# A change to a kernel

A Trainium2 kernel in raw Bass. Each change is traced through the code before it is run; then its result is given, and at the end why.

## The inputs

From the reference program:

~~~python
D_MODEL = 1024
BATCH = 1
SEQ = 256
DEPTH = 1
R_HEADS = 8
R_HEAD_DIM = 64
R_WIDTH = R_HEADS * R_HEAD_DIM
DECAY_LORA = 64
ICLR_LORA = 64
GATE_LORA = 160
LNX_EPS = 64e-5
R_COLS = 3 * R_WIDTH + DECAY_LORA + ICLR_LORA + GATE_LORA
N_Q_HEADS = 8
N_KV_HEADS = 2
GQA = N_Q_HEADS // N_KV_HEADS
HEAD_DIM = 64
N_WIDTH = N_Q_HEADS * HEAD_DIM
KV_WIDTH = N_KV_HEADS * HEAD_DIM
N_COLS = N_WIDTH + 6 * KV_WIDTH + 3 * N_Q_HEADS
CMP_BLOCK = 32
CMP_STRIDE = 16
CMP_HIDDEN = 256
SEL_BLOCK = 64
SEL_TOPK = 16
WINDOW = 512
Q_BLOCK = 128
ROPE_THETA = 500000.0
ROT_DIM = HEAD_DIM // 4
IN_COLS = R_COLS + N_COLS
MIX_WIDTH = R_WIDTH + N_WIDTH
D_FF = ((8 * D_MODEL + 3 * 256 - 1) // (3 * 256)) * 256
NORM_EPS = 1e-6
MASK = -1e30
FORCE = 1e6
DEPTH_2 = 2
CTX_LEN = 256
GRID_W = 64
N_MOD = 9
D_FF_2 = 2816
EPS = 1e-6
NEG_INF = -1e30
NA_HEADS = 4
NA_WIN_H_MAX = 8
NA_WIN_W = 16
NA_QCB = 16
NA_KCB = 32
NA_WIDTH = NA_HEADS * HEAD_DIM
POOL_WINDOWS = (2, 4, 8, 16)
POOL_GROUPS = 4
def setup_inputs(seed=0):
    out = dict(first_inputs(seed))
    for name, value in second_inputs(seed + 1).items():
        if name != "x":
            out[name + "_2"] = value
    return out
def setup_inputs(seed=0):
    import zlib
    import numpy as np
    out = dict(_drawn_inputs(seed))
    spreads = {}
    factors = {'norm_mix': 3.406,
     'w2': 3.703,
     'a0': 3.51,
     'k_k': 3.157,
     'lnx_w': 6.706,
     'lnx_b': 8.0,
     'pe_k': 8.0,
     'bk1': 8.0,
     'pe_v': 2.952,
     'bv1': 8.0,
     'norm_ffn': 3.924,
     'na_rpb_2': 8.0,
     'q_norm_g_2': 8.0,
     'k_norm_g_2': 8.0}
    for name, (base, spread) in spreads.items():
        noise = np.random.default_rng([zlib.crc32(name.encode()), seed]).standard_normal(out[name].shape)
        drawn = base * np.exp(spread * noise) if base else spread * noise
        out[name] = __import__('jax').numpy.asarray(drawn.astype(out[name].dtype))
    for name, factor in factors.items():
        out[name] = (out[name] * factor).astype(out[name].dtype)
    return out
~~~

## The kernel

This version passes the check below. Parts that the changes do not touch are left out, as marked.

~~~python
from contextlib import ExitStack
import math
import numpy as np
import concourse.bass as bass
from concourse import mybir
F32 = mybir.dt.float32
F32R = mybir.dt.float32r
I32 = mybir.dt.int32
ALU = mybir.AluOpType
ACT = mybir.ActivationFunctionType
AX_X = mybir.AxisListType.X
P = 128
D = 1024
KT = D // P
S = 256
T2 = 2 * S
FF = 2816
FT = FF // P
FH = FT // 2
R_COLS, N_COLS = 1824, 1304
LAYERS = 2
N_MOD = 9
HD = 64
# ... lines 24 to 29 stand in the diff
CHUNK = 64
NCMP = 15
def const_layout():
    names = [("ident", P), ("ones", P), ("bd", P), ("rot1", P), ("rot2", P), ("ident64", CHUNK),
             ("m_su", CHUNK), ("m_u", CHUNK), ("m16", CHUNK), ("moff", CHUNK), ("m16t", CHUNK),
             ("scan0", S), ("freq", 1), ("causal", 2 * P), ("cmp_add", 2 * NCMP), ("cmp_ok", 2 * NCMP),
             ("na_mask", S), ("cos2", S), ("sin2", S), ("pool_inv", 2 * S), ("heads", 50), ("fold", 32)]
    at, n = {}, 0
    for name, w in names:
        at[name] = (n, w)
        n += w
    return at, n
def const_array():
    at, n = const_layout()
    c = np.zeros((P, n), np.float32)
    def put(name, a):
        o, w = at[name]
        c[:, o:o + w] = np.asarray(a, np.float32).reshape(P, w)
    p = np.arange(P)[:, None]
    f = np.arange(P)[None, :]
    put("ident", p == f)
    put("ones", np.full((P, P), 1.0 / D))
    put("heads", [[float(j % 10 == 2 * (j // 10) + (q >= HD)) for j in range(50)] for q in range(P)])
    put("bd", p // HD == f // HD)
    put("fold", p % 32 == f[:, 0:32])
    r1 = np.zeros((P, P))
    r2 = np.zeros((P, P))
    for h in (0, HD):
        for i in range(8):
            r1[h + i + 8, h + i] = -1.0
            r1[h + i, h + i + 8] = 1.0
        for q in (0, 32):
            for i in range(16):
                r2[h + q + i + 16, h + q + i] = -1.0
                r2[h + q + i, h + q + i + 16] = 1.0
    put("rot1", r1)
    put("rot2", r2)
    row, col = p % CHUNK, f[:, 0:CHUNK]
    same16 = row // 16 == col // 16
    put("ident64", row == col)
    put("m_su", row < col)
    put("m_u", row <= col)
    put("m16", same16 & (row < col))
    put("moff", (row < col) & ~same16)
    put("m16t", same16 & (col < row))
    t = np.arange(S)
    put("scan0", np.broadcast_to((t % CHUNK != 0), (P, S)))
    inv = np.power(np.float32(500000.0), -np.arange(8, dtype=np.float32) * np.float32(2.0) / np.float32(16))
    fr = np.zeros(P, np.float32)
    for h in (0, HD):
        fr[h:h + 8] = inv
        fr[h + 8:h + 16] = inv
    put("freq", fr)
    put("causal", np.concatenate([np.zeros((P, P)), np.where(f <= p, 0.0, NEG)], 1))
    n_ = np.arange(NCMP)
    ok = np.concatenate([(16 * n_ + 31)[None, :] <= (i * P + p) for i in range(2)], 1)
    put("cmp_ok", ok)
    put("cmp_add", np.where(ok, 0.0, NEG))
    qc = p % 64
    kc = (t % 64)[None, :]
    c0 = np.clip(qc - 8, 0, 48)
    put("na_mask", np.where((kc >= c0) & (kc < c0 + 16), 0.0, NEG))
    inv2 = np.float32(10000.0) ** (-np.arange(0, 32, 2, dtype=np.float32) / np.float32(32))
    ang = np.zeros((P, S), np.float32)
    for h in (0, HD):
        for i in range(16):
            ang[h + i] = ang[h + i + 16] = (t // 64).astype(np.float32) * inv2[i]
            ang[h + 32 + i] = ang[h + 48 + i] = (t % 64).astype(np.float32) * inv2[i]
    put("cos2", np.cos(ang))
    put("sin2", np.sin(ang))
    pin = np.zeros((P, 2, S))
    for g, w in enumerate((2, 4, 8, 16)):
        lo = np.clip(t - w // 2, 0, S)
        hi = np.clip(t - w // 2 + w, 0, S)
        pin[(g % 2) * 64:(g % 2) * 64 + 64, g // 2] = 1.0 / (hi - lo)
    put("pool_inv", pin)
    return c
def head_rows():
    r = np.zeros((10, 5 * P), np.float32)
    for t in range(5):
# ... lines 110 to 130 left out
def wait(eng, sem, v):
    if not isinstance(v, int) or v > 0:
        eng.wait_ge(sem, v)
def chunk_loop(eng, base, n, body, lead=0, unroll=False):
# ... lines 135 to 147 left out
BATCHES = [(0, 5, 3), (5, 7, 3), (12, 8, 6)]
# ... lines 149 to 155 left out
    def __init__(self, base, raw0, name, n, kt, mt, tokens, kind, first=0, tile0=0, ada=0, ada_at=(), inner=(0, 0)):
        self.base, self.name, self.n, self.kt, self.mt = base, name, n, kt, mt
# ... lines 158 to 174 left out
def plan():
    out = []
    n_ada = [EARLY]
    def add(name, n, kt, mt, tokens, kind, first=0, tile0=0, ada_at=(), ):
        base = out[-1].end if out else 0
# ... lines 180 to 182 left out
        out.append(Product(base, raw0, name, n, kt, mt, tokens, kind, first, tile0, n_ada[0], tuple(ada_at),
                           INNER.get(name, (0, 0)) if first == 0 else (0, 0)))
# ... lines 185 to 226 left out
    for pr in products:
# ... lines 228 to 236 left out
def program(nc, dram, out):
    ctx = ExitStack()
    cursor = [16512]
    def place(name, shape, dt, off=None):
        n = int(np.prod(shape[1:])) * 4
        if off is None:
# ... lines 243 to 287 left out
    psum = ctx.enter_context(nc.psum_tensor("ps", [P, 8, 512], F32))
    ps = [psum[:, i, :] for i in range(8)]
    def con(name, lo=0, hi=None):
        o, w = CAT[name]
        return consts[:, o + lo:o + (w if hi is None else hi)]
# ... lines 293 to 303 left out
    chunk_drained = sem("chunk_drained")
# ... lines 305 to 345 left out
    for pr in products:
# ... lines 347 to 362 left out
    def split_hi(act, c, at, slot, size):
        turn, b = at
        act.wait_ge(landed[b], 16 * (turn + 1))
        wait(act, chunk_mult, c - RING + 1)
        nc.scalar.activation(w_hi[slot][:, 0:size], raw[b][:, 0:size], ACT.Copy).then_inc(hi_ready, 1)
    def split_lo(dve, c, at, slot, size, cols=None, done=None):
        turn, b = at
        dve.wait_ge(hi_ready, c + 1)
        cols = slice(0, size) if cols is None else cols
        nc.vector.tensor_tensor(w_lo[slot][:, cols], raw[b][:, cols], w_hi[slot][:, cols].bitcast(F32),
                                ALU.subtract).then_inc(lo_ready if done is None else done, 1)
    def multiply(pe, pr, c, slot, banks, lhs, rhs, start=True, stop=True, before=None):
        pe.wait_ge(lo_ready, c + 1)
        wait(pe, chunk_drained, c - RING + 1)
        for m in range(pr.mt):
            for k in range(pr.kt):
                if before is not None:
# ... lines 380 to 412 left out
        to = 2 * a
# ... lines 414 to 419 left out
    def early_ada(pe, n=1):
        for _ in range(n):
            a = early[0]
            first, _, bk = next(b for b in reversed(BATCHES) if b[0] <= a)
# ... lines 424 to 432 left out
        pr = inners[l]
        multiply_ada(pe, pr.loaded(pr.inner[0], 0, pr.inner[1] - a), ps[6 + a // 2 % 2][:, S + a % 2 * 64:S + a % 2 * 64 + 64])
    def inner_drain(dve, l, o):
        pr = inners[l]
# ... lines 437 to 444 left out
    def pe_product(pe, pr):
# ... lines 446 to 453 left out
        if pr.norm is not None:
# ... lines 455 to 459 left out
            wait(pe, chunk_drained, pr.base)
# ... lines 461 to 496 left out
        def body(c, slot, k, r, before=None):
# ... lines 498 to 503 left out
        if pr.kind in ("down", "res"):
# ... lines 505 to 524 left out
    def staged(eng, pr, split, evac, chained, evac_ada=None, hi=False):
        head = 0
        if pr.norm is not None:
# ... lines 528 to 537 left out
        soon = pr.squares is not None and pr.tokens == S and pr.ahead is not None
        def body(c, slot, k, r):
            if head + k in pr.ada_at and evac_ada is not None:
# ... lines 541 to 550 left out
        if pr.n - 1 in pr.ada_at and evac_ada is not None:
            evac_ada(pr.ada(pr.n - 1))
        if pr.ahead is not None:
# ... lines 554 to 561 left out
    chained = {pr.base: (n > 0 and products[n - 1].ahead is pr) or pr.name == "w_out" for n, pr in enumerate(products)}
    def attend_key(pr):
        return "first" if pr.name == "w_out" else int(pr.name[-1])
    def act_product(act, pr):
# ... lines 566 to 568 left out
        def evac(c, slot, i):
            if pr.squares is not None:
                for m in range(pr.mt):
                    if m < pr.mt - 1 and isinstance(i, int) and i == pr.n - 1:
                        act.wait_ge(res_drained, ress.index(pr) + 1)
                    else:
                        act.wait_ge(chunk_drained, c + 1)
                    q = pr.mt * i + m
                    b = square_buffer(pr, slot, m)
                    wait(act, sq_added, added_before(pr.squares) + q - RING + 1)
# ... lines 579 to 607 left out
            act.wait_ge(chunk_drained, c + 1)
# ... lines 609 to 611 left out
        if pr.squares is not None and pr.tokens > S:
# ... lines 613 to 616 left out
        staged(act, pr, split, evac, chained[pr.base], hi=True)
    def add_square(dve, key, q, b, t):
        dve.wait_ge(sq_ready, KT * norm_serial(key) + q + 1)
        wait(dve, sq_added, added_before(key) + q)
        nc.vector.tensor_tensor(silu_g[:, 0:t], silu_g[:, 0:t], b[:, 0:t], ALU.add).then_inc(sq_added, 1)
    def dve_product(dve, pr, step, gate=None):
# ... lines 623 to 625 left out
        def evac(c, slot, i):
            if pr.kind == "gu":
                u = gu_before[pr.base] + i
                dve.wait_ge(silu_ready, u + 1)
                nc.vector.tensor_tensor(gu[slot][:, 0:t], ps[2 * slot + 1][:, 0:t], silu_g[:, 0:t],
                                        ALU.mult).then_inc(chunk_drained, 1)
# ... lines 632 to 637 left out
            for m in range(pr.mt):
# ... lines 639 to 660 left out
                elif gate is None:
# ... lines 662 to 668 left out
                if m < pr.mt - 1 and pr.squares is not None and isinstance(i, int) and i == pr.n - 1:
                    last.then_inc(res_drained, 1)
            last.then_inc(chunk_drained, 1)
# ... lines 672 to 679 left out
            if pr.squares is not None and not (isinstance(i, int) and i == pr.n - 1):
                for m in range(pr.mt):
                    add_square(dve, pr.squares, pr.mt * i + m, square_buffer(pr, slot, m), sq_cols(pr))
        if pr.kind == "proj2":
            second_steps(pr, split, evac, lambda i: dve_second(dve, int(pr.name[-1]), i, step))
            return
        if pr.squares is not None:
            nc.vector.memset(silu_g[:, 0:sq_cols(pr)], 0.0).then_inc(sq_cleared, 1)
            dve.wait_ge(sq_cleared, norm_serial(pr.squares) + 1)
        if pr.name == "w_out":
            dve.wait_ge(lo_ready, pr.base + 1)
        staged(dve, pr, split, evac, chained[pr.base], lambda a: stream_drain(dve, a))
    squared = {pr.squares: pr for pr in products if pr.squares is not None}
    ress = [pr for pr in products if pr.kind == "res"]
    projs = [pr for pr in products if pr.kind == "proj2"]
    def sq_cols(pr):
        return T2 if pr.squares == "0.0" else pr.tokens
    def summed_last(key):
        return 1 if key == "mix" else squared[key].mt
    def added_before(key):
        return sum(KT - summed_last(k) for k in list(norms)[:norm_serial(key)])
    def halves_before(key):
        return sum(norms[k][1] // S for k in list(norms)[:norm_serial(key)])
    def flat(ap):
        return ap.rearrange("p a b -> p (a b)")
    def rs_bank(w):
        return ps[6 + w][:, w * S:(w + 1) * S]
    def norm_serial(key, a=False):
        keys = a_norms if a else list(norms)
        return keys.index(key)
    def units_before(key):
        return sum(KT * len(halves(k)) for k in a_norms[:a_norms.index(key)])
    def gain(key, k, w):
        if "." not in key:
            name, i = {"mix": ("norm_mix", k), "ffn": ("norm_ffn", k), "final2": ("final_g", k)}[key]
            return vcol(name, i)
        if key == "0.0" and w == 0:
            return first_gain[:, k:k + 1]
        l, n = int(key[0]), int(key[2])
        return gmod[:, l, n, k, w:w + 1]
    def halves(key):
        t = norms[key][1]
        if "." not in key:
            return [(0, slice(0, t))]
        return [(w, slice(w * S, (w + 1) * S)) for w in range(t // S)]
    def shift(key, k, w):
        return mod[:, int(key[0]), 3 * int(key[2]) * KT + k, w:w + 1]
    feeds = {pr.norm: pr for pr in products if pr.norm is not None}
    def splits_left(key):
        pr = feeds.get(key)
        if pr is None:
            return []
        done = 2 if any(p.ahead is pr for p in products) else 0
        return [(pr.base + i, pr.loaded(i), (pr.base + i) % RING, pr.size) for i in range(done, RING)]
    def act_norm(act, key):
        n, t = norm_serial(key), norms[key][1]
        left = splits_left(key)
        if key == "mix":
            for k in range(KT):
                wait(act, sq_added, k - RING + 1)
                nc.scalar.activation(gu[k % RING][:, 0:S], h[:, k, 0:S], ACT.Square).then_inc(sq_ready, 1)
            c, at, slot, size = left[0]
            split_hi(act, c, at, slot, size)
        act.wait_ge(ms_ready, n + 1)
        nc.scalar.activation(sd[:, 0:t // P], ps[7][:, 0:t // P], ACT.Sqrt, bias=eps[:, 0:1]).then_inc(sd_ready, 1)
        if key == "0.0":
            act.wait_ge(first_rms, 1)
            nc.scalar.activation(sd[:, 4:6], sd[:, 6:8], ACT.Sqrt, bias=eps[:, 0:1]).then_inc(first_rms, 1)
        for c, at, slot, size in left[1:-1] if key == "mix" else left:
            split_hi(act, c, at, slot, size)
        if key.startswith("final"):
            return
        unit = units_before(key)
        for k in range(KT):
            for w, c in halves(key):
                unit += 1
                act.wait_ge(nrm_ready, unit)
                if "." in key:
                    nc.scalar.activation(a_hi[:, k, c], nrm[:, k, c], ACT.Identity,
                                         bias=shift(key, k, w)).then_inc(ahi_ready, 1)
                else:
                    nc.scalar.activation(a_hi[:, k, c], nrm[:, k, c], ACT.Copy).then_inc(ahi_ready, 1)
# ... lines 762 to 767 stand in the diff
        if key in alone:
            pr = alone[key]
            pe.wait_ge(ada_drained, pr.ada0)
            multiply_ada(pe, pr.loaded(pr.inner[0], 0, 1), ps[7][:, 64:128])
        def column(j, sq, start, stop):
            return nc.tensor.matmul(ps[7][:, j:j + 1], sq, mean, start=start, stop=stop, skip_group_check=True)
        def spread(b, j, cols):
            return nc.tensor.transpose(b[:, cols], sd[:, j:j + 1].to_broadcast([P, P]), con("ident"))
        if key == "0.0":
            pe.wait_ge(ctx_squared, 1)
            tiles = [(0, 0), (1, 1), (4, 2), (5, 3)]
            for j in range(2):
                column(2 + j, ctx_sq[:, j * P:(j + 1) * P], j == 0, True)
        else:
            tiles = [(j, j) for j in range(t // P)]
        pe.wait_ge(sq_added, added_before(key) + KT - summed_last(key))
        for j, x in tiles:
            column(j, silu_g[:, x * P:(x + 1) * P], j == 0 and key != "0.0", False)
        for m in range(summed_last(key)):
            pe.wait_ge(sq_ready, KT * (n + 1) - summed_last(key) + m + 1)
            b = gu[(KT - 1) % RING] if key == "mix" else square_buffer(squared[key], (squared[key].end - 1) % RING, m)
# ... lines 789 to 794 stand in the diff
            spread(ps[6], 1, slice(S + P, T2)).then_inc(turned_ready, 1)
            pe.wait_ge(first_rms, 3)
        for w in range(t // S):
# ... lines 798 to 803 stand in the diff
        if key == "mix":
            nc.vector.memset(silu_g[:, 0:t], 0.0).then_inc(sq_cleared, 1)
            dve.wait_ge(sq_cleared, 1)
            for k in range(KT - 1):
                add_square(dve, key, k, gu[k % RING], t)
        dve.wait_ge(sd_ready, n + 1)
        inverse = nc.vector.reciprocal(sd[:, 0:t // P], sd[:, 0:t // P])
        inverse.then_inc(inv_ready, 1)
        if key == "0.0":
            dve.wait_ge(inv_ready, n + 1)
            step(nc.vector.tensor_tensor(sd[:, 6:8], ps[7][:, 4:6], sd[:, 0:2], ALU.mult))
            nc.vector.tensor_tensor(sd[:, 6:8], sd[:, 6:8], sd[:, 0:2], ALU.mult).then_inc(first_rms, 1)
            dve.wait_ge(turned_ready, 1)
            nc.vector.tensor_copy(first_rs[:], ps[6][:, S:T2])
            dve.wait_ge(first_rms, 2)
            step(nc.vector.reciprocal(sd[:, 4:6], sd[:, 4:6]))
            nc.vector.tensor_tensor(sd[:, 4:6], sd[:, 4:6], sd[:, 0:2], ALU.mult).then_inc(first_rms, 1)
        if key.startswith("final"):
            dve.wait_ge(rs_ready, halves_before(key) + 1)
            for k in range(KT):
                nc.vector.scalar_tensor_tensor(h[:, k, 0:t], h[:, k, 0:t], gain(key, k, 0), rs_bank(0), ALU.mult,
                                               ALU.mult).then_inc(out_ready, 1)
            return
        serial, nh = units_before(key), len(halves(key))
        def lower(k):
            for w, c in halves(key):
                dve.wait_ge(ahi_ready, serial + nh * k + w + 1)
                if "." in key:
                    nc.vector.scalar_tensor_tensor(a_lo[:, k, c], nrm[:, k, c], shift(key, k, w),
                                                   a_hi[:, k, c].bitcast(F32), ALU.add,
                                                   ALU.subtract).then_inc(a_ready, 1)
                else:
                    nc.vector.tensor_tensor(a_lo[:, k, c], nrm[:, k, c], a_hi[:, k, c].bitcast(F32),
                                            ALU.subtract).then_inc(a_ready, 1)
        if key == "mix":
            split_lo(dve, *left[0], slice(0, CH // 2), head_lo)
        for k in range(KT):
            for w in range(t // S):
                if k == 0:
                    dve.wait_ge(rs_ready, halves_before(key) + w + 1)
                c = slice(w * S, (w + 1) * S)
                nc.vector.scalar_tensor_tensor(nrm[:, k, c], h[:, k, c], gain(key, k, w), rs_bank(w),
                                               ALU.mult, ALU.mult).then_inc(nrm_ready, 1)
            if key == "mix" and k == 0:
                split_lo(dve, *left[1], slice(0, CH // 2), head_lo)
            if nh == 2 or k == 0 and key != "mix":
                lower(k)
            elif k > 1 or key == "mix" and k:
                lower(k - 1)
            if key == "mix" and k in (1, 2):
                split_lo(dve, *left[k - 1], slice(CH // 2, CH), lo_ready)
            if k == HEAD_K:
                for c, at, slot, size in left[-1:]:
                    split_lo(dve, c, at, slot, size)
        if nh == 1:
            lower(KT - 1)
        if key in alone:
            drain_ada(dve, alone[key].ada0, 1, ps[7][:, 64:128])
        if key == "0.0":
            for k in range(KT):
                last = nc.vector.scalar_tensor_tensor(h[:, k, 0:S], h[:, k, 0:S], vcol("norm_final", k), first_rs[:],
                                                      ALU.mult, ALU.mult)
            step(last)
    def feed_direct(sp, d0, d1):
        for d in range(d0, d1):
            if d >= 2:
                sp.wait_ge(direct_mult, d // 2)
            sp.dma_start(direct[d % 2][:], dram["w_cmp"][d]).then_inc(direct_landed[d % 2], 16)
    def dve_mods(dve, step, l, ns):
        dve.wait_ge(ada_drained, ADA * l + 12 * (ns[-1] + 1))
        for n in ns:
            g = vcol("norm_g", (3 * l + n) * KT, KT).unsqueeze(2).to_broadcast([P, KT, 2])
            j = (3 * n + 1) * KT
            last = nc.vector.scalar_tensor_tensor(gmod[:, l, n], mod[:, l, j:j + KT, :], 1.0, g, ALU.add, ALU.mult)
            if l == 0 and n == 0:
                step(last)
                nc.vector.tensor_tensor(first_gain[:], gmod[:, 0, 0, :, 0], vcol("norm_final", 0, KT), ALU.mult)
        for i, j in enumerate((2, 8)):
            if 3 * ns[0] > j or j > 3 * ns[-1] + 2:
                continue
# ... lines 884 to 974 left out
    def dve_tables(dve, step):
# ... lines 976 to 978 left out
        step(nc.vector.tensor_scalar(cos1[:], cos1[:], con("freq"), None, ALU.mult))
# ... lines 980 to 1039 left out
    def pe_fold(pe, kv):
        pe.wait_ge(part_ready, kv + 1)
        for m in range(2):
            last = nc.tensor.matmul(cmp_bank(kv, m), rt[:, kv * S + m * P:kv * S + (m + 1) * P],
                                    con("fold", 0, 2 * NCMP), start=True, stop=True)
# ... lines 1045 to 1088 left out
    def head_columns(b, src):
        for i in range(2):
            for m in range(4):
                o = 8 * i + 2 * m
                last = nc.tensor.matmul(b[:, o:o + 2], src(m, i), con("bd")[:, 0:P:HD], start=i == 0 and m == 0,
                                        stop=True, skip_group_check=True)
        return last
    def head_spread(banks):
        for m in range(4):
            for i in range(2):
                for par in range(2):
                    o = 8 * i + 2 * m + par
                    last = nc.tensor.matmul(half_of(banks, m)[par * HD:(par + 1) * HD, i * P:(i + 1) * P],
                                            head_sd[:, o:o + 1].to_broadcast([P, HD]), con("ident"), start=True,
# ... lines 1103 to 1106 left out
    def pe_ahead(pe, k):
# ... lines 1108 to 1124 left out
        elif k == 11:
            pe.wait_ge(rw_dve, RD["kinv"])
            head_spread((6, 7)).then_inc(rw_pe, 1)
            pe.wait_ge(chunk_drained, 10)
            pe_cmp(pe, 0)
    def act_ahead(act, k, c):
        A = nc.scalar.activation
        if k == 1:
            act.wait_ge(chunk_drained, 1)
            A(th[0:HD, 0, :], p1[0:HD, 12, :], ACT.Tanh)
            A(th[:, 1, :], p1[:, 13, :], ACT.Sigmoid).then_inc(rw_act, 1)
        elif k == 3:
            act.wait_ge(chunk_drained, 3)
# ... lines 1138 to 1155 left out
    def dve_ahead(dve, k):
        V = nc.vector
        dve.wait_ge(chunk_drained, k + 1)
        if k == 5:
            dve.wait_ge(rw_act, RA["sigw"])
            for m in range(4):
                last = V.tensor_tensor_scan(cum[:, m, :], con("scan0"), sig[:, m, :], 0.0, ALU.mult, ALU.add)
# ... lines 1163 to 1180 left out
    def dve_rwkv(dve, step):
        V = nc.vector
        dve.wait_ge(chunk_drained, 13)
# ... lines 1184 to 1217 left out
        for i in range(2):
            dve.wait_ge(rw_pe, RP[f"gram1.{i}"])
            x1, x3 = bank_pair(4 * i), bank_pair(4 * i + 2)
            V.tensor_tensor(a16t[i][:], x3[:, :, 0, :], bc(con("m16t"), 8), ALU.mult).then_inc(rw_dve, 1)
            V.tensor_tensor(a16[i][:], x1[:, :, 0, :], bc(con("m16"), 8), ALU.mult).then_inc(rw_dve, 1)
            V.tensor_tensor(aoff[i][:], x1[:, :, 0, :], bc(con("moff"), 8), ALU.mult)
            V.tensor_tensor(rb[i][:], x1[:, :, 1, :], bc(con("m_u"), 8), ALU.mult).then_inc(rw_dve, 1)
            dve.wait_ge(rw_dve, RD[f"a16.{i}"])
            V.tensor_tensor(tinv[i][:], a16[i][:], bc(con("ident64"), 8), ALU.add).then_inc(rw_dve, 1)
        for i in range(2):
            dve.wait_ge(rw_pe, RP[f"gram2.{i}"])
            x2 = bank_pair(4 * i + 2)
            V.tensor_tensor(ak[i][:], x2[:, :, 0, :], bc(con("m_su"), 8), ALU.mult)
            V.tensor_tensor(rk[i][:], x2[:, :, 1, :], bc(con("m_u"), 8), ALU.mult).then_inc(rw_dve, 1)
# ... lines 1232 to 1296 left out
    def pe_mean(pe):
        for m in range(2):
            last = nc.tensor.matmul(ps[YB[m]][:], con("bd"), flat(r_t[:, 2 * m:2 * m + 2, :]), start=True, stop=True)
# ... lines 1300 to 1307 left out
    def act_rwkv(act):
        A = nc.scalar.activation
        act.wait_ge(chunk_drained, 13)
# ... lines 1311 to 1343 left out
    def pe_rwkv(pe):
        M = nc.tensor.matmul
        T = nc.tensor.transpose
        ident = con("ident")
        pe.wait_ge(chunk_drained, 11)
# ... lines 1349 to 1357 left out
        for m in range(2):
            last = M(ps[6 + m][:], con("bd"), flat(kr[:, 2 * m:2 * m + 2, :]), start=True, stop=True)
# ... lines 1360 to 1366 left out
        for src in (v_t, ar[:, :, 0, :], kk[:], aa):
            for i in range(2):
# ... lines 1369 to 1375 left out
                for m in range(4):
                    last = T(ps[TOKB[e % 3]][:, m * P:(m + 1) * P], src[:, m, i * P:(i + 1) * P], ident)
# ... lines 1378 to 1434 left out
        for i in range(2):
            pe.wait_ge(rw_dve, RD[f"td.{i}"])
            eight("tdt", i, 2, of(tinv, i), lambda j, rows: con("ident64")[rows, :])
# ... lines 1438 to 1533 left out
    def jobs_first():
        out_ = []
        for m in range(4):
            for i in range(2):
# ... lines 1538 to 1544 left out
                j.mask = con("causal", P if i == 0 else 0)
# ... lines 1546 to 1594 left out
    def pe_attend(pe, key):
        _, jobs, j0 = stage_of[key]
        if key != "first":
            pe_second_end(pe, key)
        def scores(j, x):
            wait(pe, at_exp, j - 1)
# ... lines 1601 to 1604 left out
        def turn(j, x):
            for par in range(2):
                pe.wait_ge(at_norm, 2 * j + par + 1)
                wait(pe, at_pt, 2 * (j - 1) + par + 1)
                for _, off in x.values:
                    last = nc.tensor.transpose(ps[TB[par]][:, off:off + P], ee[j % 2][:, par, off:off + P],
                                               con("ident"))
                last.then_inc(at_trans, 1)
        def pv(j, x):
            pe.wait_ge(at_pt, 2 * j + 2)
            if j % 2 == 0:
                wait(pe, at_olo, j // 2 - 1)
            o = o_cols(j // 2)[:, x.col:x.col + P]
            for n, (v, off) in enumerate(x.values):
                for par in range(2):
                    last = nc.tensor.matmul(o[HALF[par]], v[par], pt[j % 2][:, par, off:off + P], start=n == 0,
                                            stop=x.cmp is None and n == len(x.values) - 1)
            if x.cmp is not None:
# ... lines 1623 to 1626 left out
        for t in range(n + 3):
            if t < n:
                scores(j0 + t, jobs[t])
            if 3 <= t < inners[key].inner[1] + 3:
# ... lines 1631 to 1633 left out
                if t % 2:
                    wait(pe, at_olo, (j0 + t - 3) // 2 - 1)
# ... lines 1636 to 1640 left out
    def act_attend(act, key):
        _, jobs, j0 = stage_of[key]
# ... lines 1643 to 1645 left out
        def exps(t, par):
# ... lines 1647 to 1649 left out
            wait(act, at_trans, 2 * (j - 2) + par + 1)
            for s in range(x.segs):
                c = slice(s * S, s * S + x.width)
                src = (ss[j % 2] if x.scaled else s_banks(j))[:, par, c]
                last = nc.scalar.activation(ee[j % 2][:, par, c], src, ACT.Exp, bias=nm[:, 2 * t + par, s:s + 1],
                                            scale=1.0 if x.scaled else SCALE if x.rn is None
# ... lines 1656 to 1658 left out
        def turned(t, par):
            j, x = j0 + t, jobs[t]
            act.wait_ge(at_trans, 2 * j + par + 1)
            if par == 0:
                wait(act, at_pv, j - 1)
# ... lines 1664 to 1678 left out
    def dve_attend(dve, key, step):
        _, jobs, j0 = stage_of[key]
        n = len(jobs)
        V = nc.vector
        if key != "first":
            dve.wait_ge(pr_dve, qd(key, "ksw"))
            dve.wait_ge(chunk_drained, projs[key].end)
        for t in range(n + 5):
            if t < n:
# ... lines 1688 to 1690 left out
                if x.scaled:
                    wait(dve, at_exp, j - 1)
# ... lines 1693 to 1706 left out
                if x.rn is not None:
# ... lines 1708 to 1714 left out
            if 1 <= t < n + 1:
# ... lines 1716 to 1718 left out
                if x.gates is not None:
# ... lines 1720 to 1738 left out
    def pe_first(pe):
        pe_mean(pe)
        for e, t in enumerate(ROT):
            last = nc.tensor.matmul(ps[e][:], con("rot1"), flat(p1[:, t:t + 2, :]), start=True, stop=True)
        last.then_inc(pr_pe, 1)
        nc.tensor.matmul(ps[4][:, 0:2 * NCMP], con("rot1"), kc[:], start=True, stop=True).then_inc(pr_pe, 1)
# ... lines 1745 to 1749 left out
        for b in range(2):
            for i in range(2):
                o = (2 * b + i) * P
                last = nc.tensor.transpose(ps[5][:, o:o + P], p1[:, 21 + 2 * b, i * P:(i + 1) * P], con("ident"))
        last.then_inc(pr_pe, 1)
        pe.wait_ge(pr_act, PA["gate"])
        for i in range(2):
            last = nc.tensor.transpose(ps[0][:, i * 24:(i + 1) * 24], sgt[0:24, i * P:(i + 1) * P],
                                       consts[0:24, CAT["ident"][0]:CAT["ident"][0] + 24])
# ... lines 1759 to 1769 left out
        for e in range(4):
            if e >= 2:
                pe.wait_ge(pr_dve, PD[f"cst{e - 2}"])
            for q in range(4):
                n = 4 * e + q
                hh, i = n // 2, n % 2
                last = nc.tensor.transpose(ps[3 + e % 2][0:NCMP, q * P:(q + 1) * P],
                                           cs[:, ((hh % 2) * 4 + hh // 2) * 2 + i, :], con("ident"))
# ... lines 1778 to 1787 left out
    def dve_first(dve, step):
# ... lines 1789 to 1819 left out
        for par in range(2):
            for i in range(2):
                m = bc(con("cmp_add", i * NCMP, (i + 1) * NCMP), 4)
# ... lines 1823 to 1837 left out
        for i in range(2):
            v = cs[:].rearrange("p (a i) n -> p a i n", i=2)[:, :, i, :]
            last = V.tensor_tensor(v, v, bc(con("cmp_ok", i * NCMP, (i + 1) * NCMP), 8), ALU.mult)
# ... lines 1841 to 1865 left out
    def pe_second(pe, pr, i, m):
        l = int(pr.name[-1])
        M = nc.tensor.matmul
        def rot(t, b, o):
            return M(ps[b][:, o:o + S], con("rot2"), p2[:, 8 + t, 0:S], start=True, stop=True)
        def turn(tile, b):
            for k in range(4):
                last = nc.tensor.transpose(ps[b][:, k * P:(k + 1) * P], p2[:, tile, k * P:(k + 1) * P], con("ident"))
            last.then_inc(pr_pe, 1)
        if (i, m) == (3, 0):
            pe.wait_ge(chunk_drained, pr.base + 2)
# ... lines 1877 to 1881 left out
        elif (i, m) == (4, 0):
            pe.wait_ge(chunk_drained, pr.base + 3)
            pe.wait_ge(pr_dve, qd(l, "rope01"))
            for j in range(4):
                for t in range(4 if j < 2 or l == 0 else 0):
                    M(ps[6][:, S + q_col(j, t):S + q_col(j, t) + 2], q_squares[t][:, j * P:(j + 1) * P],
                      con("bd")[:, 0:P:HD], start=j == 0 and t == 0, stop=True, skip_group_check=True)
                last = M(ps[6][:, S + k_col(j):S + k_col(j) + 2], q_squares[4][:, j * P:(j + 1) * P],
                         con("bd")[:, 0:P:HD], start=False, stop=True, skip_group_check=True)
            last.then_inc(pr_pe, 1)
            M(ps[6][:, 0:S], con("rot2"), p2[:, 12, 0:S], start=False, stop=True,
# ... lines 1893 to 1896 left out
        elif (i, m) == (5, 1):
            pe.wait_ge(pr_dve, qd(l, "rn"))
            for j in range(4):
                for par in range(2):
                    o = k_col(j) + par
                    last = M(ps[6][HALF[par], j * P:(j + 1) * P], rn[:, o:o + 1].to_broadcast([P, HD]), con("ident"),
# ... lines 1903 to 1905 left out
            pe.wait_ge(chunk_drained, pr.base + 5)
# ... lines 1907 to 1910 left out
    def pe_second_end(pe, l):
        pe.wait_ge(chunk_drained, projs[l].end)
# ... lines 1913 to 1921 left out
    def pe_mixed(pe, l, k):
        _, jobs, j0 = stage_of[l]
# ... lines 1924 to 1947 left out
    def dve_second(dve, l, i, step):
        V = nc.vector
        def rope(t, n, b, t1, t2):
            x = p2[:, 8 + t:8 + t + n, 0:S]
            V.tensor_tensor(t1, x, bc(con("cos2"), n), ALU.mult)
            step(V.tensor_tensor(t2, ps[b][:, 0:n * S].rearrange("p (a b) -> p a b", a=n), bc(con("sin2"), n),
                                 ALU.mult))
            V.tensor_tensor(x, t1, t2, ALU.add).then_inc(pr_dve, 1)
        def bias(q):
            v = nb[:, q].rearrange("p i (r c) -> p (i r) c", c=64)
            step(V.tensor_copy(nbt[:], v[:, :, ::-1]))
            m = con("na_mask").rearrange("p (r c) -> p r c", c=64)
# ... lines 1960 to 2023 left out
    def pool_mix(pool, l):
# ... lines 2025 to 2029 left out
        for w in range(2 if l == 0 else 1):
# ... lines 2031 to 2035 left out
            inv = con("pool_inv").rearrange("p (a b) -> p a b", a=2)
# ... lines 2037 to 2052 left out
    def take(n):
        return [("product", todo.pop(0)) for _ in range(n)]
    def take_ffn():
        n = 1
        while n < len(todo) and todo[n].norm is None and todo[n].kind in ("gu", "down"):
# ... lines 2058 to 2072 left out
    def _(sp):
# ... lines 2074 to 2077 left out
        for pr in products:
# ... lines 2079 to 2125 left out
    def _(pool):
# ... lines 2127 to 2129 left out
        for l in range(LAYERS):
            pool.wait_ge(chunk_drained, projs[l].base + 4)
            pool_mix(pool, l)
    @block.tensor
    def _(pe):
# ... lines 2135 to 2150 left out
    def _(act):
# ... lines 2152 to 2156 left out
        for kind, x in flow:
            if kind == "norm":
                if drained:
                    act.wait_ge(chunk_drained, drained)
# ... lines 2161 to 2175 left out
    def _(dve):
# ... lines 2177 to 2301 left out
~~~

## The check

Each version is built for the chip and then run in the instruction-level simulator with its race detector on. The run must end, and the outputs must be finite and agree with the reference within bounds. A version can fail by a data race, a semaphore race, a deadlock, NaN or inf, wrong values, a read of memory that it has not written, or a refusal by the build. The simulator fills memory that was never written with NaN and refuses most reads of bytes that still belong to an earlier tile. The race detector takes semaphore waits and drains, with what follows from them, as order. Queue order serves between TensorE's matmuls and transposes, except in the row-tile case below; on another engine it does not order a compute instruction's write after an earlier compute instruction's read, whatever the distance. It also counts as data races, when nothing orders them, two engines on one PSUM bank and 32-partition quadrant, reads included; two matmuls from different row tiles of one tiling mode into one bank and quadrant; and two Pool instructions in which different Q7 cores both read or both write the same 16 partitions, the cores being counted from each operand's start partition. A wait on an engine's compute instruction covers its earlier compute instructions. Most reads of SBUF or PSUM bytes last written under another tensor's name are refused, padding included.

## Change 1, to the kernel above

~~~diff
--- before.py
+++ after.py
@@ -24,6 +24,7 @@
 NEG = -1e30
 RING = 3
 HEAD_K = KT // 2
+IDLE_ROOT, IDLE_SCALE = 3, 6
 CH = KT * 2 * P
 DECAY = math.exp(-0.5)
 SCALE = HD ** -0.5
@@ -762,6 +763,14 @@
             if key == "mix" and k == HEAD_K - 1:
                 c, at, slot, size = left[-1]
                 split_hi(act, c, at, slot, size)
+    def keep_running(pe, key, n):
+        pr = feeds.get(key)
+        if pr is None:
+            return
+        wait(pe, chunk_drained, pr.base - 1)
+        b = ps[2 * ((pr.base + 1) % RING) + 1]
+        for _ in range(n):
+            nc.tensor.matmul(b[:, 0:P], con("ident"), con("bd"), start=True, stop=True)
     def pe_norm(pe, key):
         n, t = norm_serial(key), norms[key][1]
         mean = con("ones")[:, 0:1]
@@ -789,6 +798,7 @@
             for j, x in tiles:
                 last = column(j, b[:, x * P:(x + 1) * P], False, m == summed_last(key) - 1)
         last.then_inc(ms_ready, 1)
+        keep_running(pe, key, IDLE_ROOT)
         pe.wait_ge(inv_ready, n + 1)
         if key == "0.0":
             spread(ps[6], 0, slice(S, S + P))
@@ -798,6 +808,7 @@
             for j in range(2):
                 last = spread(rs_bank(w), (4 if key == "0.0" and w == 0 else 2 * w) + j, slice(j * P, (j + 1) * P))
             last.then_inc(rs_ready, 1)
+        keep_running(pe, key, IDLE_SCALE)
     def dve_norm(dve, key, step):
         n, t = norm_serial(key), norms[key][1]
         left = splits_left(key)
~~~

### Trace

1. The diff, in order.
   - Hunk 1 adds the Python constants `IDLE_ROOT, IDLE_SCALE = 3, 6`.
   - Hunk 2 adds `keep_running`: a wait on `chunk_drained`, then n fp32 matmuls of `con("ident")` by `con("bd")` into 128 columns of PSUM bank 1, 3 or 5.
   - Hunk 3 calls it with 3 after `last.then_inc(ms_ready, 1)`.
   - Hunk 4 calls it with 6 after `last.then_inc(rs_ready, 1)`.
   - No semaphore gains an increment, and no SBUF tensor is added.

2. Legality. Both operands are [128, 128] in SBUF, and the output is [128, 128] fp32, 512 bytes inside one 2 KiB bank. `pe_mean` already uses `con("bd")` as stationary operand, and `head_spread` uses `con("ident")` as moving operand against fp32 data. Each new matmul is its own group with `start=True, stop=True`. Form and size are legal.

3. Bank arithmetic. With RING = 3, base % 3 = 0 gives slot 1 and bank 3; 1 gives slot 2 and bank 5; 2 gives slot 0 and bank 1. Chunk base-2 shares that slot, since (base-2) % 3 = (base+1) % 3. `wait(pe, chunk_drained, pr.base - 1)` covers chunks 0 to base-2. The norm itself uses `ps[7]` for columns, `rs_bank(w)` in 6 and 7, and `ps[6]` in the "0.0" case. Its live statistics therefore share no bank with the idle matmuls.

4. Could the last chunk, base-1, still be being read in that bank if some product maps slots to banks differently? Before hunk 3, PE runs `pe.wait_ge(sq_ready, KT * (n + 1) - summed_last(key) + m + 1)`. At the last m, ACT's square follows `act.wait_ge(chunk_drained, c + 1)` with c the last chunk. The earlier m of that chunk may use `res_drained`, but the last m does not. So the last chunk is drained before the first idle matmul whatever its bank, and the added wait is already implied when the squared product ends at pr.base.

5. Could the wait deadlock? For a norm after a product, step 4 shows the count arriving from work that does not depend on `ms_ready`; `ms_ready` is also incremented before the call. The second call asks for the same value. For "mix", with the first product at base 0, the argument is -1 and `wait` emits nothing. For "final" norms that feed no product, `feeds.get` gives None and the function returns. No cycle appears.

6. Do the idle results harm a later group? The next writer of that slot is chunk base+1, on the same engine. The Trainium skill's PSUM page says matmuls start and complete in program order, so the writes land in order. A group's first matmul with `start=True` clears has_written bits, so the idle product is overwritten. A consumer waiting on a later PE instruction covers the idle ones. Row tiles do not enter, since K is 128.

7. Could the clearing hurt an open accumulation? The norm's only open sum is in `ps[7]`, closed by `last` before hunk 3; the spreads are transposes in 6 and 7. A zero region is one bank, so banks 1, 3 and 5 cannot reach them. `alone` uses `ps[7][:, 64:128]`, also outside.

8. Does another engine touch banks 1, 3 or 5 during a norm? ACT reads `ps[7]`. DVE reads `ps[7]`, `ps[6]` and `rs_bank`. `drain_ada` for `alone` reads bank 7. Inner ada uses banks 6 and 7. The bank of `stream_drain` is left out.

9. The "mix" norm is the bare case: bank 3 without a wait. `BATCHES = [(0, 5, 3), (5, 7, 3), (12, 8, 6)]` may name bank 3 for the first two early batches. A batch open or being drained there would be damaged; where `early_ada` is called is left out. Printed lines before and inside the mix norm hold no such use, and no chunk has run yet.

10. Is `con("bd")` loaded by the mix norm? PE already reads `con("ones")` and `con("ident")` there, and "bd" is the next name in the same `consts` tensor. Whether one DMA fills them all is left out. No printed line shows a split.

11. Weighing. No printed line yields a fault. The riskiest access is the unwaited write to bank 3 in "mix"; for the other norms the line that closes it is the `sq_ready` wait of step 4, and for "mix" the absence of any earlier chunk leaves only the unseen early batches and constant load. The forecast is a pass, the added matmuls being dead work that keeps the array busy.

Verdict before the run: it passes the check (chance of passing: 77 in 100).

### Result

The version read memory that it had not written, or went out of bounds.

~~~text
RuntimeError: Attempt to read data for sbuf tensor consts_sb_63 (id: 20) accessed memory that's uninitialized
~~~

## Trying a fix

The message names tensor `consts_sb_63`, id 20: an instruction read constants that nothing had written. Step 10 asked this about `con("bd")` and dismissed it for want of a printed split. `const_layout` puts "ident" at columns 0 to 127, "ones" at 128 to 255 and "bd" at 256 to 383. Before the change, `pe_norm` for "mix" read only "ones" column 0 and "ident". The new matmul line adds all of "bd", and for "mix" its wait argument is -1, so it waits for nothing. The constants are likely loaded in parts, with "bd" in a later one. The repair can supply operands already needed by this norm. Using "ident" twice does so for both calls, whereas a load wait would rest on lines left out and delay the norm.

~~~diff
--- before.py
+++ after.py
@@ -771,5 +771,5 @@
         b = ps[2 * ((pr.base + 1) % RING) + 1]
         for _ in range(n):
-            nc.tensor.matmul(b[:, 0:P], con("ident"), con("bd"), start=True, stop=True)
+            nc.tensor.matmul(b[:, 0:P], con("ident"), con("ident"), start=True, stop=True)
     def pe_norm(pe, key):
         n, t = norm_serial(key), norms[key][1]
~~~

The "ident" columns lie before the "ones" column that PE reads earlier in the same norm, so a leading load likely covers both. Shape, dtype, bank and counts stay as they were. Two risks remain: "ident" may be awaited only through `inv_ready`, after the first call, and an early batch in bank 3 may still be open or draining during "mix", a fault that the first one would have hidden. Neither is closed by a printed line, but a pass is the likelier outcome. Chance of passing: 68 in 100.

The patched version passed the check.

The pass confirms that "bd" was the unwritten slice and that "ident" had been written when the first idle matmul read it; the patched version was not run on a chip. That the constants load in parts was a guess at left-out lines, and so was the cover of "ident" before `inv_ready`. The patch cures the fault, adds no wait and keeps both calls with 3 and 6 matmuls. It gives up only the "bd" operand, whose product appears unused.

## Why change 1 failed

The rule comes from the check: a matmul's read of never-written memory is refused, even for a dead result. Before the change no printed line of the "mix" norm read "bd", which protected it. On a chip (not run) the matmul would read whatever those bytes held, but the next group in bank 3 starts with `start=True`, which by the Trainium skill's PSUM page overwrites. By that reading only the checker objects.

The trace in hindsight. Step 10 asked the right question and did not close it. It called "bd" "the next name in the same `consts` tensor", but one tensor need not mean one load. Even "already" was too strong: the printed norm reads only column 0 of "ones" before the first idle matmuls, and its `spread` reads "ident" only after `pe.wait_ge(inv_ready, n + 1)`, which follows them. That "ident" was in place by then is shown by the pass of the patched version, not by those lines. The step then took the lack of a printed split as reassurance.

The printed readers of "bd" gave a warning. `pe_rwkv` reads it after `pe.wait_ge(chunk_drained, 11)`, and the (4, 0) branch of `pe_second` after `pe.wait_ge(chunk_drained, pr.base + 3)`. These lines cast doubt on the early read without settling it.

Step 2 cited `pe_mean` for "bd", which shows a legal operand but not an early one. Step 11 then ranked the write to bank 3 in "mix" as the riskiest access, when the read of "bd" by the same matmul was the unproven one.

To carry over. When added work reads a slice of a shared constant tensor earlier than its other readers do, find the write and the wait for that very slice; a neighbouring slice already in use does not show that this one has landed, and a dead result does not excuse the read from the check.
